# Filler matmuls in the TensorE prologue and final-norm tail to hold the array clock up

A Trainium2 kernel in raw Bass, reviewed for correctness before it was run.

## The reference

~~~python
import jax, jax.numpy as jnp
from jax import lax
import numpy as np
D_MODEL = 1024
BATCH = 1
SEQ = 128
DEPTH = 2
DEC_BATCH = 1
DEC_SEQ = 1024
PAST_LEN = 128
GRID_W = 64
GROUP_W = 256
D_MIX = 4 * GROUP_W
HEAD_DIM = 64
A_HEADS = 4
CHUNK = 128
C_Q_HEADS = 4
C_KV_HEADS = 2
C_GROUPS = C_Q_HEADS // C_KV_HEADS
WINDOW = 128
QBLK = 128
D_HEADS = 4
WIN_R = 8
WIN_C = 16
CONV_W = 3
ROPE_BASE = 10000.0
EPS = 1e-6
NEG = -1e30
SPLIT_SIZES = (GROUP_W, GROUP_W, GROUP_W,
               GROUP_W, GROUP_W, GROUP_W, GROUP_W,
               C_Q_HEADS * HEAD_DIM, C_KV_HEADS * HEAD_DIM, C_KV_HEADS * HEAD_DIM, GROUP_W,
               D_HEADS * HEAD_DIM, D_HEADS * HEAD_DIM, D_HEADS * HEAD_DIM, GROUP_W)
D_IN = 7 * GROUP_W + (C_Q_HEADS + 2 * C_KV_HEADS) * HEAD_DIM + GROUP_W + 3 * D_HEADS * HEAD_DIM + GROUP_W
kernel_name = 'hybrid_diffusion_denoise_step'
def rmsnorm(x, g):
    xf = x.astype(jnp.float32)
    y = xf * lax.rsqrt(jnp.mean(xf * xf, axis=-1, keepdims=True) + EPS)
    return (y * g.astype(jnp.float32)).astype(x.dtype)
def modulate(x, cond, g, w_mod, b_mod):
    mod = jax.nn.silu(cond) @ w_mod + b_mod
    shift, scale, gate = jnp.split(mod[:, None, :], 3, axis=-1)
    return rmsnorm(x, g) * (1 + scale) + shift, gate
def split_proj(p):
    idx = [int(i) for i in np.cumsum(SPLIT_SIZES)[:-1]]
    return jnp.split(p, idx, axis=-1)
def rope1d(x, pos):
    half = x.shape[-1] // 2
    freqs = ROPE_BASE ** (-jnp.arange(half, dtype=jnp.float32) / half)
    ang = pos.astype(jnp.float32)[:, None] * freqs
    cos = jnp.cos(ang)[:, None, :].astype(x.dtype)
    sin = jnp.sin(ang)[:, None, :].astype(x.dtype)
    x1, x2 = x[..., :half], x[..., half:]
    return jnp.concatenate([x1 * cos - x2 * sin, x1 * sin + x2 * cos], axis=-1)
def rope2d(x):
    t = jnp.arange(x.shape[1])
    half = x.shape[-1] // 2
    return jnp.concatenate([rope1d(x[..., :half], t // GRID_W),
                            rope1d(x[..., half:], t % GRID_W)], axis=-1)
def sink_softmax(s, sink):
    s = s.astype(jnp.float32)
    sink = sink.astype(jnp.float32)
    m = jnp.maximum(jnp.max(s, axis=-1, keepdims=True), sink)
    e = jnp.exp(s - m)
    return e / (jnp.sum(e, axis=-1, keepdims=True) + jnp.exp(sink - m))
def chunk_mlp(u, v, w_s, b_s):
    B, T, _ = v.shape
    n = T // CHUNK
    vh = v.reshape(B, n, CHUNK, A_HEADS, HEAD_DIM)
    vf = vh.astype(jnp.float32)
    vh = (vf * lax.rsqrt(jnp.mean(vf * vf, axis=-1, keepdims=True) + EPS)).astype(v.dtype)
    mixed = jnp.einsum('hpq,bnqhd->bnphd', w_s, vh) + b_s.T[None, None, :, :, None]
    return u * mixed.reshape(B, T, GROUP_W)
def short_conv(bg, cg, h, w_conv):
    xc = cg * h
    xp = jnp.pad(xc, ((0, 0), (1, 1), (0, 0)))
    y = w_conv[0] * xp[:, :-2] + w_conv[1] * xp[:, 1:-1] + w_conv[2] * xp[:, 2:]
    return bg * y
def dense_attn(q, k, v, sink):
    B, L, Hkv, G, dh = q.shape
    nb = L // QBLK
    scale = dh ** -0.5
    qb = jnp.moveaxis(q.reshape(B, nb, QBLK, Hkv, G, dh), 1, 0)
    def block(qi):
        s = jnp.einsum('bqhgd,bkhd->bhgqk', qi, k).astype(jnp.float32) * scale
        if sink is None:
            p = jax.nn.softmax(s, axis=-1)
        else:
            p = sink_softmax(s, sink.reshape(Hkv, G)[None, :, :, None, None])
        return jnp.einsum('bhgqk,bkhd->bqhgd', p.astype(v.dtype), v)
    o = lax.map(block, qb)
    return jnp.moveaxis(o, 0, 1).reshape(B, L, Hkv * G * dh)
def window_attn(q, k, v, kc, vc, sink):
    B, T, Hq, dh = q.shape
    nb = T // QBLK
    scale = dh ** -0.5
    qb = q.reshape(B, nb, QBLK, C_KV_HEADS, C_GROUPS, dh)
    pad = ((0, 0), (QBLK, QBLK), (0, 0), (0, 0))
    kp = jnp.pad(k, pad).reshape(B, nb + 2, QBLK, C_KV_HEADS, dh)
    vp = jnp.pad(v, pad).reshape(B, nb + 2, QBLK, C_KV_HEADS, dh)
    kw = jnp.concatenate([kp[:, :-2], kp[:, 1:-1], kp[:, 2:]], axis=2)
    vw = jnp.concatenate([vp[:, :-2], vp[:, 1:-1], vp[:, 2:]], axis=2)
    n = np.arange(nb)[:, None, None]
    p = np.arange(QBLK)[None, :, None]
    j = np.arange(3 * QBLK)[None, None, :]
    kpos = (n - 1) * QBLK + j
    qpos = n * QBLK + p
    mask = jnp.asarray((np.abs(kpos - qpos) <= WINDOW) & (kpos >= 0) & (kpos < T))
    s_loc = jnp.einsum('bnqhgd,bnjhd->bnhgqj', qb, kw).astype(jnp.float32) * scale
    s_loc = jnp.where(mask[None, :, None, None], s_loc, NEG)
    s_ctx = jnp.einsum('bnqhgd,blhd->bnhgql', qb, kc).astype(jnp.float32) * scale
    pr = sink_softmax(jnp.concatenate([s_loc, s_ctx], axis=-1),
                      sink.reshape(C_KV_HEADS, C_GROUPS)[None, None, :, :, None, None]).astype(v.dtype)
    p_loc, p_ctx = pr[..., :3 * QBLK], pr[..., 3 * QBLK:]
    o = (jnp.einsum('bnhgqj,bnjhd->bnqhgd', p_loc, vw)
         + jnp.einsum('bnhgql,blhd->bnqhgd', p_ctx, vc))
    return o.reshape(B, T, Hq * dh)
def neighbourhood_attn(q, k, v, kc, vc, rpb):
    B, T, H, dh = q.shape
    rows = T // GRID_W
    kr = min(WIN_R, rows)
    scale = dh ** -0.5
    qg = q.reshape(B, rows, GRID_W, H, dh)
    kg = k.reshape(B, rows, GRID_W, H, dh)
    vg = v.reshape(B, rows, GRID_W, H, dh)
    cols = np.arange(GRID_W)
    cstart = np.clip(cols - WIN_C // 2, 0, GRID_W - WIN_C)
    col_idx = cstart[:, None] + np.arange(WIN_C)
    dc = col_idx - cols[:, None] + (WIN_C - 1)
    rpb_c = rpb[:, :, dc]
    def one_row(r):
        rs = jnp.clip(r - kr // 2, 0, rows - kr)
        ridx = rs + jnp.arange(kr)
        k_nb = jnp.take(kg, ridx, axis=1)[:, :, col_idx]
        v_nb = jnp.take(vg, ridx, axis=1)[:, :, col_idx]
        qr = lax.dynamic_index_in_dim(qg, r, axis=1, keepdims=False)
        s_loc = jnp.einsum('bchd,brcwhd->bhcrw', qr, k_nb).astype(jnp.float32) * scale
        bias = jnp.transpose(jnp.take(rpb_c, ridx - r + (WIN_R - 1), axis=1), (0, 2, 1, 3))
        s_loc = s_loc + bias[None].astype(jnp.float32)
        s_ctx = jnp.einsum('bchd,blhd->bhcl', qr, kc).astype(jnp.float32) * scale
        s = jnp.concatenate([s_loc.reshape(B, H, GRID_W, kr * WIN_C), s_ctx], axis=-1)
        pr = jax.nn.softmax(s, axis=-1).astype(v.dtype)
        p_loc = pr[..., :kr * WIN_C].reshape(B, H, GRID_W, kr, WIN_C)
        p_ctx = pr[..., kr * WIN_C:]
        return (jnp.einsum('bhcrw,brcwhd->bchd', p_loc, v_nb)
                + jnp.einsum('bhcl,blhd->bchd', p_ctx, vc))
    o = lax.map(one_row, jnp.arange(rows))
    return jnp.moveaxis(o, 0, 1).reshape(B, T, H * dh)
def project(x, cond, g, w_mod, b_mod, w_in):
    h, gate = modulate(x, cond, g, w_mod, b_mod)
    return split_proj(h @ w_in), gate
def branches_ab(parts, w_s, b_s, w_conv):
    au, av, az, bb, bc, bh, bz = parts
    ya = chunk_mlp(au, av, w_s, b_s) * jax.nn.silu(az)
    yb = short_conv(bb, bc, bh, w_conv) * jax.nn.silu(bz)
    return ya, yb
def context_layer(x, c_ctx, g, w_mod, b_mod, w_in, w_out, w_s, b_s, w_conv, sink):
    B, L, _ = x.shape
    parts, gate = project(x, c_ctx[None, :], g, w_mod, b_mod, w_in)
    ya, yb = branches_ab(parts[:7], w_s, b_s, w_conv)
    cq, ck, cv, cz, dq, dk, dv, dz = parts[7:]
    ck = ck.reshape(B, L, C_KV_HEADS, HEAD_DIM)
    cv = cv.reshape(B, L, C_KV_HEADS, HEAD_DIM)
    dk = dk.reshape(B, L, D_HEADS, HEAD_DIM)
    dv = dv.reshape(B, L, D_HEADS, HEAD_DIM)
    yc = dense_attn(cq.reshape(B, L, C_KV_HEADS, C_GROUPS, HEAD_DIM), ck, cv, sink) * jax.nn.silu(cz)
    yd = dense_attn(dq.reshape(B, L, D_HEADS, 1, HEAD_DIM), dk, dv, None) * jax.nn.silu(dz)
    y = jnp.concatenate([ya, yb, yc, yd], axis=-1) @ w_out
    return x + gate * y, ck, cv, dk, dv
def latent_layer(x, c, kc, vc, kd, vd, g, w_mod, b_mod, w_in, w_out, w_s, b_s, w_conv, sink, rpb):
    B, T, _ = x.shape
    parts, gate = project(x, c, g, w_mod, b_mod, w_in)
    ya, yb = branches_ab(parts[:7], w_s, b_s, w_conv)
    cq, ck, cv, cz, dq, dk, dv, dz = parts[7:]
    cq = rope2d(cq.reshape(B, T, C_Q_HEADS, HEAD_DIM))
    ck = rope2d(ck.reshape(B, T, C_KV_HEADS, HEAD_DIM))
    cv = cv.reshape(B, T, C_KV_HEADS, HEAD_DIM)
    yc = window_attn(cq, ck, cv, kc, vc, sink) * jax.nn.silu(cz)
    yd = neighbourhood_attn(dq.reshape(B, T, D_HEADS, HEAD_DIM), dk.reshape(B, T, D_HEADS, HEAD_DIM),
                            dv.reshape(B, T, D_HEADS, HEAD_DIM), kd, vd, rpb) * jax.nn.silu(dz)
    y = jnp.concatenate([ya, yb, yc, yd], axis=-1) @ w_out
    return x + gate * y
def setup_inputs(seed: int = 0) -> dict:
    key = jax.random.key(seed)
    ks = jax.random.split(key, 20)
    nrm = jax.random.normal
    f32 = jnp.float32
    return {
        'x_prompt': nrm(ks[0], (BATCH, SEQ, D_MODEL), f32),
        'x_sample': nrm(ks[1], (DEC_BATCH, DEC_SEQ, D_MODEL), f32),
        'cache_c_k': nrm(ks[2], (DEC_BATCH, DEPTH, PAST_LEN, C_KV_HEADS, HEAD_DIM), f32),
        'cache_c_v': nrm(ks[3], (DEC_BATCH, DEPTH, PAST_LEN, C_KV_HEADS, HEAD_DIM), f32),
        'cache_d_k': nrm(ks[4], (DEC_BATCH, DEPTH, PAST_LEN, D_HEADS, HEAD_DIM), f32),
        'cache_d_v': nrm(ks[5], (DEC_BATCH, DEPTH, PAST_LEN, D_HEADS, HEAD_DIM), f32),
        'c': nrm(ks[6], (DEC_BATCH, D_MODEL), f32),
        'c_ctx': nrm(ks[7], (D_MODEL,), f32),
        'norm_g': 1.0 + 0.02 * nrm(ks[8], (DEPTH, D_MODEL), f32),
        'w_mod': 0.5 * D_MODEL ** -0.5 * nrm(ks[9], (DEPTH, D_MODEL, 3 * D_MODEL), f32),
        'b_mod': 0.02 * nrm(ks[10], (DEPTH, 3 * D_MODEL), f32),
        'w_in': D_MODEL ** -0.5 * nrm(ks[11], (DEPTH, D_MODEL, D_IN), f32),
        'w_out': D_MIX ** -0.5 * nrm(ks[12], (DEPTH, D_MIX, D_MODEL), f32),
        'w_s': CHUNK ** -0.5 * nrm(ks[13], (DEPTH, A_HEADS, CHUNK, CHUNK), f32),
        'b_s': 1.0 + 0.02 * nrm(ks[14], (DEPTH, A_HEADS, CHUNK), f32),
        'w_conv': CONV_W ** -0.5 * nrm(ks[15], (DEPTH, CONV_W, GROUP_W), f32),
        'sink': 0.5 * nrm(ks[16], (DEPTH, C_Q_HEADS), f32),
        'rpb': 0.1 * nrm(ks[17], (DEPTH, D_HEADS, 2 * WIN_R - 1, 2 * WIN_C - 1), f32),
        'final_g': 1.0 + 0.02 * nrm(ks[18], (D_MODEL,), f32),
    }
def reference(x_prompt, x_sample, cache_c_k, cache_c_v, cache_d_k, cache_d_v, c, c_ctx,
              norm_g, w_mod, b_mod, w_in, w_out, w_s, b_s, w_conv, sink, rpb, final_g):
    xp = x_prompt
    xs = x_sample
    ck_list, cv_list, dk_list, dv_list = [], [], [], []
    for l in range(DEPTH):
        xp, ck, cv, dk, dv = context_layer(xp, c_ctx, norm_g[l], w_mod[l], b_mod[l], w_in[l], w_out[l],
                                           w_s[l], b_s[l], w_conv[l], sink[l])
        ck_list.append(ck)
        cv_list.append(cv)
        dk_list.append(dk)
        dv_list.append(dv)
        xs = latent_layer(xs, c, cache_c_k[:, l], cache_c_v[:, l], cache_d_k[:, l], cache_d_v[:, l],
                          norm_g[l], w_mod[l], b_mod[l], w_in[l], w_out[l], w_s[l], b_s[l], w_conv[l],
                          sink[l], rpb[l])
    y_prompt = rmsnorm(xp, final_g)
    y_sample = rmsnorm(xs, final_g)
    state_c_k = jnp.stack(ck_list, axis=1)
    state_c_v = jnp.stack(cv_list, axis=1)
    state_d_k = jnp.stack(dk_list, axis=1)
    state_d_v = jnp.stack(dv_list, axis=1)
    return (y_prompt, y_sample, state_c_k, state_c_v, state_d_k, state_d_v)
_drawn_inputs = setup_inputs
def setup_inputs(seed=0):
    import zlib
    import numpy as np
    out = dict(_drawn_inputs(seed))
    spreads = {}
    factors = {'cache_c_k': 8.0,
     'cache_c_v': 7.693,
     'cache_d_k': 6.697,
     'cache_d_v': 5.416,
     'norm_g': 2.882,
     'b_s': 8.0,
     'sink': 64.0,
     'rpb': 64.0,
     'final_g': 2.874}
    for name, (base, spread) in spreads.items():
        noise = np.random.default_rng([zlib.crc32(name.encode()), seed]).standard_normal(out[name].shape)
        drawn = base * np.exp(spread * noise) if base else spread * noise
        out[name] = __import__('jax').numpy.asarray(drawn.astype(out[name].dtype))
    for name, factor in factors.items():
        out[name] = (out[name] * factor).astype(out[name].dtype)
    return out
~~~

## The kernel before

This version passed the check below.

Parts that the change does not touch are left out, as marked.

~~~python
from collections import namedtuple
from contextlib import ExitStack
import numpy as np
import concourse.bass as bass
from concourse import mybir
F32 = mybir.dt.float32
F32R = mybir.dt.float32r
I32 = mybir.dt.int32
ALU = mybir.AluOpType
ACT = mybir.ActivationFunctionType
AX_X = mybir.AxisListType.X
P = 128
D_MODEL = 1024
DEPTH = 2
SEQ = 128
DEC_SEQ = 1024
T = DEC_SEQ + SEQ
KT = D_MODEL // P
CH = 384
NCH = T // CH
TT = T // P
LT = DEC_SEQ // P
GRID_W = 64
ROWS = DEC_SEQ // GRID_W
WIN_R = 8
WIN_C = 16
HEAD_DIM = 64
EPS = 1e-6
NEG = -1e30
SCALE = HEAD_DIM ** -0.5
ROPE_BASE = 10000.0
TILES = [("ck", 0), ("cv", 0), ("cq", 0), ("cz", 0), ("cq", 1), ("cz", 1),
# ... lines 33 to 36 left out
N_IN = len(TILES)
NO = {x: n for n, x in enumerate(TILES)}
N_TILES = N_IN + KT
STEPS = [(n, c) for c in range(NCH) for n in range(2)] + [(n, c) for n in range(2, N_IN) for c in range(NCH)]
OUT_STEPS = [(f, c) for f in range(KT) for c in range(2)] + [(f, 2) for f in range(KT)]
OUT_0 = len(STEPS)
N_W = N_IN + 2 * KT
COLUMNS = {"au": 0, "av": 256, "az": 512, "bb": 768, "bc": 1024, "bh": 1280, "bz": 1536, "cq": 1792,
           "ck": 2048, "cv": 2176, "cz": 2304, "dq": 2560, "dk": 2816, "dv": 3072, "dz": 3328}
C_HEADS = (0, 2, 1, 3)
COPIED = ("av", "bc", "cq", "ck", "cv", "dv", "dk", "dq")
RSQRT_MAGIC = 0x5F3759DF
QR, QC = 8, 16
KR, KC = QR + WIN_R // 2, 2 * WIN_C
BLK_R = P // KC
N_CG = GRID_W // QC
N_BLK = ROWS // BLK_R
BIAS_CLASS = (0, 1, 1, 2)
N_CLASS = 3
TABLES = 4
S_W = P + KR * KC
PROBS = 4
# ... lines 59 to 62 left out
GROUPS = (("C", 0), ("C", 1), ("D", 0), ("D", 1))
UNITS = [(mixer, i, t, r) for mixer, t in GROUPS for i in range(LT + 1) for r in range(2)]
NU = len(UNITS)
GROUP_U = 2 * (LT + 1)
GROUP_P = LT + 1
# ... lines 68 to 71 left out
N_TABLES = 4 * 2 * N_CLASS
READERS = [[u for u in range(NU) if UNITS[u][0] == "D" and UNITS[u][1] < LT and bias_table(u) == m]
           for m in range(N_TABLES)]
def build(nc, xT, cond, w_mod, w_mod0, b_mod, norm_g, final_g, w_tiles, w_sT, b_s, w_conv, sink, rpb,
          cckT, ccv, cdkT, cdv, ident_c, rope_c, band_c, row_c, col_c, yT, sckT, scvT, sdkT, sdvT):
    with ExitStack() as ctx:
        def sb(name, shape, dt=F32):
            return ctx.enter_context(nc.sbuf_tensor(name, shape, dt))
        def sem(name):
            return ctx.enter_context(nc.semaphore(name))
        x_kept = nc.dram_tensor("x_kept", [P, KT, T], F32, kind="Internal").ap()
# ... lines 83 to 98 left out
        layer_g = sb("layer_g", [P, DEPTH, KT])
        ones = sb("ones", [P, P])
        silu = sb("silu", [P, KT, 2])
        fin_g = sb("fin_g", [P, KT])
# ... lines 103 to 106 left out
        psum = ctx.enter_context(nc.psum_tensor("psum", [P, 8, 512], F32))
# ... lines 108 to 113 left out
        V_CTX, V_CACHE = N_CG * N_BLK, N_CG * N_BLK + 1
# ... lines 115 to 125 left out
        BANK_A = 6
        LAT, CTX = slice(0, DEC_SEQ), slice(DEC_SEQ, T)
# ... lines 128 to 130 left out
        RSTD_BANK = 3
        def norm_sums(tiles):
            for t in tiles:
                last = nc.tensor.matmul(psum[:, BANK_A, t:t + 1], squares[:, t * P:(t + 1) * P], ones[:, 0:1],
                                        start=True, stop=True)
            return last
        def rsqrt(own, settle, out, v, s0, s1):
# ... lines 138 to 153 left out
        consts_in = sem("consts_in")
        x_in = [sem(f"x_in{k}") for k in range(KT)]
        masks_in = sem("masks_in")
        mod_taken = sem("mod_taken")
# ... lines 158 to 161 left out
        wmod_used = sem("wmod_used")
        modrow_ready = sem("modrow_ready")
        modT_ready = sem("modT_ready")
        x_squared = sem("x_squared")
# ... lines 166 to 169 left out
        CONSTS = 4
# ... lines 171 to 176 left out
        each = ["scaled", "h_hi_ready", "h_lo_ready",
                "chunk_done", "free0", "free1", "free2", "cv_in", "tanh_ready",
                "cv_turned", "cv_natural", "dv_turned", "dv_natural", "av_turned", "av_natural", "av_normal",
                "mixed", "mix_read", "ya_ready", "bc_used", "swap_ready", "cos_ready", "rope_ready",
                "zeros_put", "bias_ready", "sink_put",
                "scores_ready", "biased", "expd", "normed", "turned", "copied", "values_ready", "gated",
                "y_hi_ready", "y_lo_ready", "x_chunk", "x_saved", "x_sq", "sq_added",
                "sums_ready", "diag_ready", "rstd_ready"]
        Signals = namedtuple("Signals", both + each)
        for_both = [sem(n) for n in both]
        signals = [Signals(*for_both, *[sem(f"{n}_{layer}") for n in each]) for layer in range(DEPTH)]
        RAW = (w_raw[:, 0], w_raw[:, 1], flat_table[:, 0:D_MODEL].rearrange("p (k n) -> p k n", k=KT),
# ... lines 189 to 257 left out
        BLOCKS = [len(unit_values(u)) for u in range(NU)]
# ... lines 259 to 267 left out
        BANK_S, BANK_O = 3, 7
        MISC = slice(P, 4 * P)
        LAYER_IN = 5
        LAST = DEPTH - 1
# ... lines 272 to 274 left out
        MOD_AT = [8, 10, 11, 13, 16, 17, 18, 19] + [23, 24, 25, 26, 28, 29, 30, 31] + [37, 38, 39, 40, 41, 42, 44, 45]
        SUM_AT = {21: (0, 0), 23: (0, 1), 33: (1, 0), 35: (1, 1), 52: (2, 0), 54: (2, 1)}
        TURN_MOD_AT = {22: (0, 0), 24: (0, 1), 34: (1, 0), 36: (1, 1), 53: (2, 0), 55: (2, 1)}
# ... lines 278 to 289 left out
        S_AT = ({12 + 2 * j: (2 * j, 2 * j + 1) for j in range(9)}
                | {30 + 2 * j: (18 + 2 * j, 19 + 2 * j) for j in range(4)} | {38: (26,)}
                | {42 + 2 * j: (27 + 2 * j, 28 + 2 * j) for j in range(4)} | {50: (35,)})
        V_AT = {s + 2: pairs for s, pairs in S_AT.items()}
        S_STEP = {p: s for s, pairs in S_AT.items() for p in pairs}
# ... lines 295 to 300 left out
        CV_AT = {7 + q: q for q in range(3)}
        DV_AT = {25 + j: (0, j) for j in range(6)} | {37 + j: (1, j) for j in range(6)}
        AV_AT = {46 + q: q for q in range(6)}
        MIX_AT = {56 + q: q for q in range(6)}
        MIX_VISITS = {56: range(3), 58: range(3, 6)}
        ROPE_AT = {6: 0, 9: 1, 15: 2}
        ROPED = (slots[:, 2, LAT], slots[:, 0, LAT], slots[:, 1, LAT])
        ROPE_TILE = (NO["ck", 0], NO["cq", 0], NO["cq", 1])
# ... lines 309 to 320 left out
        V_GROUPS = [range(3 * j, min(3 * j + 3, V_CTX + 1)) for j in range(6)]
        Y_ORDER = [4, 5, 6, 7, 2, 3, 0, 1]
        DONE = {at: g + 1 for g, at in enumerate(STEPS)}
        N_STEPS = OUT_0 + len(OUT_STEPS)
        ENDS = ([DONE[n, NCH - 1] - 1 for n in range(N_IN)] + [OUT_0 + 2 * f + 1 for f in range(KT)]
                + [OUT_0 + 2 * KT + f for f in range(KT)])
        HIGH_AT = {w: ENDS[w - 2] for w in range(2, N_W)}
        OUT_W = [N_IN + f + (KT if c == 2 else 0) for f, c in OUT_STEPS]
        N_SPLIT = 2 * KT
        MAKE_AT = {17: (0, 3), 18: (3, 6), 19: (6, 9), 20: (9, 12), 21: (12, 15), 22: (15, 16)}
        SPREAD = (5, 7, 6)
        SCALED = ((3, 4, 6), (5, 7))
# ... lines 333 to 348 left out
        MOD_W = 2 * D_MODEL
# ... lines 350 to 359 left out
        AHEAD = 3
        HALVES = ([(slice(0, 2 * CH), 0)], pieces(NCH - 1))
        ROW_BANK, TURN_BANK, SUM_BANK = 6, 7, 0
# ... lines 363 to 366 left out
        def sync_start(sp):
# ... lines 368 to 371 left out
            for k in range(KT):
                sp.dma_start(xy[:, k], xT[k]).then_inc(x_in[k], 16)
            for k in range(KT):
                if k >= 3:
# ... lines 376 to 382 left out
        def pool_start(pool):
            low_half(pool, 0, 0)
            pool.wait_ge(pro_norm[0], TT)
            low_half(pool, 0, 1)
            pool.wait_ge(masks_in, 16 * 3)
        def scalar_start(act):
            def copy_row(k):
                act.wait_ge(wmod_used, k + 1)
                if k >= AHEAD:
                    act.wait_ge(modT_ready, k - AHEAD + 1)
                nc.scalar.copy(modrow[:, k % AHEAD], psum[:, ROW_BANK, 0:2 * P]).then_inc(modrow_ready, 1)
            def make_high(k, i):
                act.wait_ge(signals[0].scaled, first_count(k, i))
                for cols, cnd in first_parts(k)[i]:
                    last = nc.scalar.activation(h_hi[:, k, cols], first_scaled[k % 2][:, cols], ACT.Identity,
                                                bias=mods[:, 0, k, cnd:cnd + 1])
                last.then_inc(signals[0].h_hi_ready, 1)
            act.wait_ge(consts_in, 16 * CONSTS)
            nc.scalar.activation(tanh_c, cond_sb, ACT.Tanh, scale=0.5).then_inc(cond_tanh, 1)
            for k in range(KT):
                act.wait_ge(x_in[k], 16)
                if k > 2:
                    act.wait_ge(squares_added, k - 2)
                nc.scalar.activation(square_of(k) if k else squares, xy[:, k], ACT.Square).then_inc(x_squared, 1)
            high_half(act, 0, 0)
            copy_row(0)
            high_half(act, 0, 1)
            copy_row(1)
            copy_row(2)
            def copy_rstd(c):
                act.wait_ge(pro_norm[1], 3 * (c + 1))
                nc.scalar.copy(first_rstd[:, cols_of(c)], psum[:, RSTD_BANK + c, 0:CH]).then_inc(pro_copied, 1)
            copy_rstd(0)
            copy_rstd(1)
            for k in range(KT):
                for i in range(len(first_parts(k))):
                    make_high(k, i)
                    if k == 0 and i == 0:
                        copy_rstd(2)
                if k + AHEAD < KT:
                    copy_row(k + AHEAD)
                if k == KT - 2:
                    act.wait_ge(pro_half, 1)
                    high_half(act, 0, 2, (0,))
        def tensor_start(pe):
            s = signals[0]
            def make_rows(k):
                pe.wait_ge(wmod_in[k % 3], 16 * (k // 3 + 1))
                if k >= 1:
                    pe.wait_ge(modrow_ready, k)
                for i in range(2):
                    for q in range(4):
                        last = nc.tensor.matmul(psum[32 * q:32 * q + 32, ROW_BANK, 0:2 * P], silu_c[:, 4 * i + q, :],
                                                wmod_sb[:, k % 3, (4 * i + q) * 2 * P:(4 * i + q + 1) * 2 * P],
                                                start=(i == 0), stop=(i == 1), skip_group_check=True)
                last.then_inc(wmod_used, 1)
            def turn_row(k):
                pe.wait_ge(modrow_ready, k + 1)
                if k >= 1:
                    pe.wait_ge(mod_taken, k)
                for j in range(2):
                    last = nc.tensor.transpose(psum[:, TURN_BANK, j * P:(j + 1) * P], modrow[:, k % AHEAD, j * P:(j + 1) * P],
                                               ident[:, :])
                last.then_inc(modT_ready, 1)
            def spread(c):
                for t in range(3 * c, 3 * c + 3):
                    pe.wait_ge(pro_norm[0], t + 1)
                    nc.tensor.matmul(psum[:, RSTD_BANK + c, (t % 3) * P:(t % 3 + 1) * P], ones[:, :], diag[:, t],
                                     start=True, stop=True).then_inc(pro_norm[1], 1)
            def project(k, c):
                if c == 0 and k % 4 == 0:
                    pe.wait_ge(s.lo_ready, k // 4 + 1)
                if k == 0 or c != 1:
                    pe.wait_ge(s.h_lo_ready, first_count(k, c if k == 0 else c // 2))
                for n in range(2):
                    if k == 0 and n == 1:
                        pe.wait_ge(pro_copied, c + 1)
                    if k % 4 == 0 and c == 0 and n == 1:
                        pe.wait_ge(s.lo_ready, 2 + k // 4 + 1)
                    for w, h in ((w_hi, h_hi), (w_hi, h_lo), (w_lo, h_hi)):
                        last = nc.tensor.matmul(psum[:, 3 * n + c, 0:CH], w[:, n, k, :], h[:, k, cols_of(c)],
                                                start=(k == 0 and w is w_hi and h is h_hi),
                                                stop=(k == KT - 1 and w is w_lo), skip_group_check=True)
                    if k == KT - 1:
                        last.then_inc(s.chunk_done, 1)
                    if (k, c, n) == (KT // 2 - 1, NCH - 1, 1):
                        last.then_inc(pro_half, 1)
            def sums(c):
                pe.wait_ge(squares_added, KT - 2 + c + 1)
                for t in range(3 * c, 3 * c + 3):
                    nc.tensor.matmul(psum[:, SUM_BANK, t:t + 1], squares[:, t * P:(t + 1) * P], ones[:, 0:1],
                                     start=True, stop=True).then_inc(pro_sums, 1)
            pe.wait_ge(cond_ready, 1)
            pe.wait_ge(pro_ones, 1)
            pe.wait_ge(consts_in, 16 * CONSTS)
            make_rows(0)
            sums(0)
            turn_row(0)
            sums(1)
            sums(2)
            make_rows(1)
            turn_row(1)
            make_rows(2)
            for c in range(NCH):
                spread(c)
            for k in range(KT):
                project(k, 0)
                if k + AHEAD < KT:
                    make_rows(k + AHEAD)
                project(k, 1)
                if k + 2 < KT:
                    turn_row(k + 2)
                project(k, 2)
        def vector_start(dve):
            s = signals[0]
            step = [0]
            def own(ins):
                ins.then_inc(pro_step, 1)
                step[0] += 1
            def settle():
                dve.wait_ge(pro_step, step[0])
            def take_mods(k):
                sums = small[:, 4, 0:4].rearrange("p (j c) -> p j c", j=2)
                src = psum[:, TURN_BANK, 0:2 * P].rearrange("p (j q m) -> p j m q", j=2, q=4)[:, :, 0:2, :]
                dve.wait_ge(modT_ready, k + 1)
                settle()
                nc.vector.tensor_reduce(sums, src, AX_X, ALU.add).then_inc(mod_taken, 1)
                dve.wait_ge(mod_taken, k + 1)
                dst = mods[:, 0].rearrange("p (a k) c -> p a k c", a=3)[:, 0:2, k, :]
                own(nc.vector.tensor_tensor(dst, sums, dst, ALU.add))
                settle()
                own(nc.vector.tensor_scalar(mods[:, 0, KT + k], mods[:, 0, KT + k], 1.0, layer_g[:, 0, k:k + 1],
                                            ALU.add, ALU.mult))
                settle()
            def make_scaled(k, i):
                if k >= 2:
                    dve.wait_ge(s.h_lo_ready, first_count(k - 2, len(first_parts(k - 2)) - 1))
                for cols, cnd in first_parts(k)[i]:
                    last = nc.vector.scalar_tensor_tensor(first_scaled[k % 2][:, cols], xy[:, k, cols],
                                                          mods[:, 0, KT + k, cnd:cnd + 1], first_rstd[:, cols],
                                                          ALU.mult, ALU.mult)
                last.then_inc(s.scaled, 1)
            def make_low(k, i):
                dve.wait_ge(s.h_hi_ready, first_count(k, i))
                for cols, cnd in first_parts(k)[i]:
                    last = nc.vector.scalar_tensor_tensor(h_lo[:, k, cols], first_scaled[k % 2][:, cols],
                                                          mods[:, 0, k, cnd:cnd + 1], h_hi[:, k, cols],
                                                          ALU.add, ALU.subtract)
                last.then_inc(s.h_lo_ready, 1)
            own(nc.vector.memset(silu_c, 0.0))
            nc.vector.memset(ones[:, :], 1.0).then_inc(pro_ones, 1)
            dve.wait_ge(cond_tanh, 1)
            settle()
# ... lines 536 to 573 left out
        def sync_layer(sp, layer):
# ... lines 575 to 614 left out
            for g in range(OUT_0):
# ... lines 616 to 620 left out
                if g == 5:
                    sp.wait_ge(s.chunk_done, 5)
                    sp.dma_start(vD(0)[:, V_CACHE], cdv[layer, :, 0, :]).then_inc(s.cache0_in, 16)
                    if layer > 0:
# ... lines 625 to 672 left out
        def pool_layer(pool, layer, step):
# ... lines 674 to 688 left out
            table_at = {m: S_STEP[READERS[m - TABLES][-1] // 2] for m in range(TABLES, N_TABLES)}
            for g in range(N_STEPS):
                for w in range(2, N_W):
                    if HIGH_AT[w] == g:
# ... lines 693 to 704 left out
                for m, at in table_at.items():
                    if at == g:
                        make_table(m)
                if layer < LAST and g >= N_STEPS - 2:
                    low_half(pool, layer + 1, g - (N_STEPS - 2))
        def scalar_layer(act, layer):
            s = signals[layer]
# ... lines 712 to 717 left out
            def copy_part(n, c):
                part, t = TILES[n]
                act.wait_ge(s.chunk_done, DONE[n, c])
                bank = (3 if n == 1 else 0) + c
                signal = s.cv_in if n == 1 else (s.free0, s.free1, s.free2)[c]
                scale = -SCALE if part[1] == "q" else 1.0
                cols = cols_of(c)
                if part == "dv":
# ... lines 726 to 734 left out
                    first = c * CH // GRID_W
                    src = psum[:, bank, 0:rows * GRID_W].rearrange("p (r c) -> p r c", c=GRID_W)
                    for q in range(N_CG):
                        col = d_keys(q)[1]
                        to = v_group(t, q)[:, first * KC:(first + rows) * KC]
                        last = nc.scalar.copy(to.rearrange("p (r c) -> p r c", c=KC), src[:, :, col:col + KC])
                    if c == NCH - 1:
                        last = nc.scalar.copy(slots[:, dv_pair[t][0], CTX], psum[:, bank, CH - P:CH])
                    last.then_inc(signal, 1)
                    if c == NCH - 1:
                        part_read(s, act, n)
# ... lines 746 to 763 left out
                if part == "dq":
                    for lo, hi in ((0, 6), (6, 8), (8, 12), (12, 16)):
                        if lo * GRID_W // CH != c:
                            continue
                        rg = lo // QR
                        src = psum[:, bank, lo * GRID_W - c * CH:hi * GRID_W - c * CH]
                        to = dst[:, rg * QR * GRID_W:(rg + 1) * QR * GRID_W].rearrange(
                            "p (g r c) -> p g r c", g=N_CG, r=QR)[:, :, lo - rg * QR:hi - rg * QR, :]
                        last = nc.scalar.mul(to.rearrange("p g r c -> p r g c"),
                                             src.rearrange("p (r g c) -> p r g c", g=N_CG, c=QC), scale)
                    if c == NCH - 1:
                        last = nc.scalar.mul(dst[:, CTX], psum[:, bank, CH - P:CH], scale)
                    last.then_inc(signal, 1)
                    return
                nc.scalar.mul(dst[:, cols], psum[:, bank, 0:CH], scale).then_inc(signal, 1)
                if c == NCH - 1 and part in ("ck", "cv", "dk"):
                    if n == 1:
# ... lines 781 to 785 left out
            def tanh_part(n, c):
                part, t = TILES[n]
                act.wait_ge(s.chunk_done, DONE[n, c])
                if c == 0:
                    if (part, t) == ("cz", 1):
# ... lines 791 to 817 left out
            def natural(g):
                if g in CV_AT:
                    q = CV_AT[g]
                    act.wait_ge(s.cv_turned, q + 1)
                    if q == 0:
                        act.wait_ge(s.chunk_done, DONE[0, NCH - 1])
                    nc.scalar.copy(vC[:, 3 * q:3 * q + 3, :], psum[:, BANK_O, MISC].rearrange("p (t d) -> p t d", t=3)
                                   ).then_inc(s.cv_natural, 1)
                if g in DV_AT:
# ... lines 827 to 835 left out
                    nc.scalar.copy(vD(t)[:, blocks[0]:blocks[0] + w, :],
                                   psum[:, BANK_O, P:P + w * P].rearrange("p (b d) -> p b d", d=P)
                                   ).then_inc(s.dv_natural, 1)
                if g in AV_AT:
# ... lines 840 to 843 left out
                    nc.scalar.copy(vA[:, 3 * (q % 3):3 * (q % 3) + 3, P * (q // 3):P * (q // 3) + P],
                                   psum[:, BANK_O, MISC].rearrange("p (t d) -> p t d", t=3)).then_inc(s.av_natural, 1)
            def y_high(c):
                act.wait_ge(s.chunk_done, OUT_0 - 3 + c + 1)
                for k in Y_ORDER:
                    if k >= 4:
# ... lines 850 to 858 left out
            for g, (n, c) in enumerate(STEPS):
# ... lines 860 to 864 left out
                for w in range(2, N_W):
                    if HIGH_AT[w] == g:
                        act.wait_ge(s.chunk_done, g + 1)
                        high_half(act, layer, w, (1,) if (layer, w) == (0, 2) else (0, 1))
                for u in units_of(S_AT.get(g, ())):
# ... lines 870 to 875 left out
            for st, (f, c) in enumerate(OUT_STEPS):
                g = OUT_0 + st
                for w in range(2, N_W):
                    if HIGH_AT[w] == g:
                        act.wait_ge(s.chunk_done, g + 1)
                        high_half(act, layer, w)
                if layer < LAST and st == len(OUT_STEPS) - 2:
                    act.wait_ge(s.chunk_done, g + 1)
                    high_half(act, layer + 1, 0)
                if st == 2:
# ... lines 886 to 901 left out
        def tensor_layer(pe, layer):
            s = signals[layer]
            PASSES = ((w_hi, h_hi), (w_hi, h_lo), (w_lo, h_hi))
            def product(w, k, cols, bank, order, turn):
                a, h = PASSES[turn]
                return nc.tensor.matmul(psum[:, bank, 0:CH], a[:, w % 2, k, :], h[:, k, cols],
                                        start=(turn == 0 and k == order[0]), stop=(turn == 2 and k == order[-1]))
            def scores(p):
                u = 2 * p
                parts = [score_pieces(u), score_pieces(u + 1)]
                for b in range(len(parts[0])):
                    for r in range(2):
                        src, at, width = parts[r][b]
                        last = nc.tensor.matmul(psum[:, unit_bank(u + r), at:at + width], queries(u + r),
                                                src, start=True, stop=True, skip_group_check=True)
                        if b == len(parts[0]) - 1:
                            last.then_inc(s.scores_ready, 1)
            def turn_probs(u):
                pe.wait_ge(s.normed, u + 1)
                for b in range(BLOCKS[u]):
                    last = nc.tensor.transpose(psum[:, unit_bank(u), b * P:(b + 1) * P],
                                               prob[:, u % PROBS, b * P:(b + 1) * P], ident[:, :])
                last.then_inc(s.turned, 1)
            def values(p):
                u = 2 * p
                for b in range(BLOCKS[u]):
                    for r in range(2):
                        q = block_queries(u, b)
                        at = slice(values_at(p).start + q.start, values_at(p).start + q.stop)
                        last = nc.tensor.matmul(psum[64 * r:64 * r + 64, BANK_O, at], unit_values(u + r)[b],
                                                prob[:, (u + r) % PROBS, b * P + q.start:b * P + q.stop], start=(b == 0),
                                                stop=(b == BLOCKS[u] - 1), skip_group_check=True)
                last.then_inc(s.values_ready, 1)
            def turn_rows(sources, signal):
                for b, src in enumerate(sources):
                    last = nc.tensor.transpose(psum[:, BANK_O, (b + 1) * P:(b + 2) * P], src, ident[:, :])
                last.then_inc(signal, 1)
            def mix(q):
                j = q // 3
                for i in range(3):
                    t = 3 * (q % 3) + i
                    for r in range(2):
                        last = nc.tensor.matmul(psum[64 * r:64 * r + 64, BANK_S + q % 3, i * P:(i + 1) * P],
                                                vA[:, t, (2 * j + r) * 64:(2 * j + r + 1) * 64],
                                                wsT[:, 2 * j + r, :], start=True, stop=True,
                                                skip_group_check=True)
                last.then_inc(s.mixed, 1)
            def mod_sums(j, c):
                for q in range(4):
                    last = nc.tensor.matmul(psum[32 * q:32 * q + 32, BANK_O, P:P + 256], ones[:, 0:32],
                                            mod_part[c][:, q * 256:(q + 1) * 256],
                                            start=True, stop=True, skip_group_check=True)
                last.then_inc(s.mod_sum, 1)
            def mod_turn(j, c):
                for f in range(2):
                    last = nc.tensor.transpose(psum[:, BANK_O, (f + 1) * P:(f + 2) * P],
                                               mod_row[f], ident[:, :])
                last.then_inc(s.mod_turned, 1)
# ... lines 960 to 1014 left out
            def sum_tokens(at, lo, hi, adds):
                pe.wait_ge(at.sq_added, adds)
                norm_sums(range(lo, hi)).then_inc(at.sums_ready, 1)
            def sum_last(at):
                pe.wait_ge(at.sq_added, squares_in(len(OUT_STEPS) - 2))
                pe.wait_ge(at.x_sq, len(OUT_STEPS))
                for t in range(6, TT):
                    tokens = slice(t * P, (t + 1) * P)
                    nc.tensor.matmul(psum[:, BANK_A, t:t + 1], squares[:, tokens], ones[:, 0:1], start=True, stop=False)
                    last = nc.tensor.matmul(psum[:, BANK_A, t:t + 1], slots[:, 9 + (KT - 1) % 2, tokens], ones[:, 0:1],
                                            start=False, stop=True)
                last.then_inc(at.sums_ready, 1)
            def spread_tokens(at, lo, hi):
                for t in range(lo, hi):
                    pe.wait_ge(at.diag_ready, t + 1)
                    nc.tensor.matmul(psum[:, SPREAD[t // 3], (t % 3) * P:(t % 3 + 1) * P], ones[:, :],
                                     diag_of(t), start=True, stop=True).then_inc(at.rstd_ready, 1)
            order = range(KT)
            for g, (n, c) in enumerate(STEPS):
# ... lines 1034 to 1042 left out
                for turn in range(3):
                    for at, k in enumerate(order):
# ... lines 1045 to 1062 left out
                        last = product(n, k, cols_of(c), (3 if n == 1 else 0) + c, order, turn)
                last.then_inc(s.chunk_done, 1)
                if g in V_AT:
                    first, last = V_AT[g][0], V_AT[g][-1]
# ... lines 1067 to 1079 left out
                    for p in V_AT[g]:
                        values(p)
                if g in S_AT:
                    first, last = S_AT[g][0], S_AT[g][-1]
                    if first == 0:
                        pe.wait_ge(s.layer_in, 16 * LAYER_IN * (layer + 1))
                        pe.wait_ge(s.rope_ready, 2)
                    if first <= GROUP_P <= last:
                        pe.wait_ge(s.rope_ready, 3)
                    if first == 2 * GROUP_P:
                        part_read(s, pe, NO["dk", 0])
                        for b in range(NCH):
                            part_read(s, pe, NO["dq", 0], b)
                    if first == 3 * GROUP_P:
                        part_read(s, pe, NO["dk", 1])
                        for b in range(NCH):
                            part_read(s, pe, NO["dq", 1], b)
                    for p in S_AT[g]:
                        scores(p)
            order = Y_ORDER
            for st, (f, c) in enumerate(OUT_STEPS):
                w = OUT_W[st]
                if st < 3:
                    pe.wait_ge((s.free0, s.free1, s.free2)[st], N_IN - 1)
                else:
                    pe.wait_ge(s.x_chunk, st - 2)
                for turn in range(3):
                    for at, k in enumerate(order):
                        place = KT * turn + at
                        if place == 18 and st == 16:
                            sum_tokens(s, 0, 6, squares_in(15))
                        if place == 21 and st == 17:
                            spread_tokens(s, 0, 6)
                        if at % 4 == 0 and turn == 0:
                            pe.wait_ge(s.hi_ready, halves_until(layer, w) + at // 4 + 1)
                        if at % 4 == 0 and turn == 2:
                            pe.wait_ge(s.lo_ready, halves_until(layer, w) + at // 4 + 1)
                        if f == 0 and turn == 0:
                            pe.wait_ge(s.y_hi_ready, KT * c + at + 1)
                        if f == 0 and turn == 1:
                            pe.wait_ge(s.y_lo_ready, KT * c + at + 1)
                        last = product(w, k, cols_of(c), st % 3, order, turn)
                last.then_inc(s.chunk_done, 1)
            if layer == LAST:
                sum_last(s)
                spread_tokens(s, 6, TT)
        def vector_layer(dve, layer, told, pending):
            s = signals[layer]
            def tell(ins, signal=s.dve_step):
                ins.then_inc(signal, 1)
                told[signal.name] = told.get(signal.name, 0) + 1
                pending[signal.name] = (signal, told[signal.name])
            def settle():
                for signal, count in pending.values():
                    dve.wait_ge(signal, count)
                pending.clear()
            def make_scaled(to, c, k):
                banks = len(SCALED[c == 2])
                if KT * c + k >= banks:
                    dve.wait_ge(signals[to].h_lo_ready, KT * c + k - banks + 1)
                for cols, cnd in pieces(c):
                    at = part_of(c, cols)
                    last = nc.vector.scalar_tensor_tensor(scaled_at(c, k)[:, at], xy[:, k, cols],
                                                          mods[:, to, KT + k, cnd:cnd + 1], rstd_at(c)[:, at],
                                                          ALU.mult, ALU.mult)
                tell(last, signals[to].scaled)
            def make_low(to, c, k):
                dve.wait_ge(signals[to].h_hi_ready, KT * c + k + 1)
                for cols, cnd in pieces(c):
                    last = nc.vector.scalar_tensor_tensor(h_lo[:, k, cols], scaled_at(c, k)[:, part_of(c, cols)],
                                                          mods[:, to, k, cnd:cnd + 1], h_hi[:, k, cols],
                                                          ALU.add, ALU.subtract)
                last.then_inc(signals[to].h_lo_ready, 1)
            def make_rstd(at, lo, hi):
                dve.wait_ge(at.sums_ready, 1 if lo == 0 else 2)
                norm_rsqrt(tell, settle, lo, hi)
                for t in range(lo, hi):
                    nc.vector.tensor_scalar(diag_of(t), ident[:, :], small[:, 1, t:t + 1], None, ALU.mult
                                            ).then_inc(at.diag_ready, 1)
            def y_of(part, t):
                return xy[:, 2 * "abcd".index(part[0]) + t]
            def multiply(g):
                k = g % KT
                if k == 0 and g > 0:
                    dve.wait_ge(s.mod_sum, 2 * (g // KT))
                dve.wait_ge((s.mod_in0, s.mod_in1)[g % 2], 16 * (g // 2 + 1))
                settle()
                for cnd in range(2):
                    if k == 0:
                        ins = nc.vector.tensor_scalar(mod_part[cnd], mod_rows[g % 2], silu[:, k, cnd:cnd + 1],
# ... lines 1170 to 1175 left out
            def mods_at(g):
                if sum_at(layer, g):
# ... lines 1178 to 1180 left out
                    for f in range(2):
                        last = nc.vector.tensor_copy(mod_row[f], psum[:, BANK_O, (f + 1) * P:(f + 2) * P])
                    tell(last, s.mod_copied)
                if turn_mod_at(layer, g):
# ... lines 1185 to 1188 left out
                    to = dst.rearrange("p (q f) -> p q f", f=2)
                    sums = psum[:, BANK_O, P:P + 256].rearrange("p (f q m) -> p q f m", f=2, q=4)
                    tell(nc.vector.tensor_tensor(to, sums[:, :, :, 0], to, ALU.add), s.mod_read)
                    if j == 2:
                        settle()
                        tell(nc.vector.scalar_tensor_tensor(dst, dst, 1.0, layer_g[:, 1], ALU.add, ALU.mult))
            def rope(j):
# ... lines 1196 to 1198 left out
                if j == 0:
                    dve.wait_ge(s.rope_in, 16 * (layer + 1))
                    dve.wait_ge(s.chunk_done, DONE[0, NCH - 1])
                settle()
                tell(nc.vector.stream_shuffle(swapped, raw, [(i + 16) % 32 for i in range(32)]), s.swap_ready)
# ... lines 1204 to 1209 left out
            def take_part(n, c):
# ... lines 1211 to 1217 left out
                if part[1] == "z":
# ... lines 1219 to 1225 left out
                    return
                dve.wait_ge(s.chunk_done, DONE[n, c])
                told[freed.name] = n - 1
                if part == "bh":
# ... lines 1230 to 1326 left out
            def gate_pair(pair):
                mixer, i, t, _ = UNITS[2 * pair]
                settle()
                y, out = xy[:, (4 if mixer == "C" else 6) + t], psum[:, BANK_O, values_at(pair)]
                if mixer == "D" and i < LT:
                    rg, cg = divmod(i, N_CG)
# ... lines 1333 to 1392 left out
            for st, (f, c) in enumerate(OUT_STEPS):
# ... lines 1394 to 1396 left out
                else:
                    dve.wait_ge((s.x_loaded2, s.x_loaded3)[f % 2], 16 * (f // 2 + 1 + KT // 2 * layer))
                dve.wait_ge(s.chunk_done, g + 1)
                settle()
                for cols, cnd in pieces(c):
# ... lines 1402 to 1440 left out
        with nc.Block() as block:
# ... lines 1442 to 1459 left out
            def _(act):
                scalar_start(act)
                for layer in range(DEPTH):
                    scalar_layer(act, layer)
            @block.tensor
            def _(pe):
                tensor_start(pe)
# ... lines 1467 to 1515 left out
def kernel(x_prompt, x_sample, cache_c_k, cache_c_v, cache_d_k, cache_d_v, c, c_ctx, norm_g, w_mod, b_mod,
# ... lines 1517 to 1561 left out
    args = {k: nc.dram_tensor("in_" + k, v.shape, F32, kind="ExternalInput").ap() for k, v in data.items()}
    args |= {k: nc.dram_tensor("out_" + k, s, F32, kind="ExternalOutput").ap() for k, s in outs.items()}
# ... lines 1564 to 1570 left out
~~~

## The change

TensorE idles while the input tiles arrive and again around the last row norm, and an idle spell drops its clock to half rate. The change adds a helper, `keep_clock`, that waits on a semaphore and then issues a few throwaway matmuls of `ones` by `ones` into a PSUM bank whose contents are not wanted. It is called three times before the first projection and twice in the last layer around `sum_last`, so that the useful matmuls that follow run at full clock. No result is meant to change.

~~~diff
--- before.py
+++ after.py
@@ -423,8 +423,12 @@
                     copy_row(k + AHEAD)
                 if k == KT - 2:
                     act.wait_ge(pro_half, 1)
                     high_half(act, 0, 2, (0,))
+        def keep_clock(bank, signal, count, n):
+            nc.tensor.wait_ge(signal, count)
+            for _ in range(n):
+                nc.tensor.matmul(psum[:, bank, 0:P], ones[:, :], ones[:, :], start=True, stop=True)
         def tensor_start(pe):
             s = signals[0]
             def make_rows(k):
                 pe.wait_ge(wmod_in[k % 3], 16 * (k // 3 + 1))
@@ -474,16 +478,19 @@
                                      start=True, stop=True).then_inc(pro_sums, 1)
             pe.wait_ge(cond_ready, 1)
             pe.wait_ge(pro_ones, 1)
             pe.wait_ge(consts_in, 16 * CONSTS)
+            keep_clock(RSTD_BANK + 2, x_in[KT // 2], 16, 16)
+            keep_clock(RSTD_BANK + 2, x_in[KT - 1], 16, 6)
             make_rows(0)
             sums(0)
             turn_row(0)
             sums(1)
             sums(2)
             make_rows(1)
             turn_row(1)
             make_rows(2)
+            keep_clock(RSTD_BANK + 2, modrow_ready, 2, 4)
             for c in range(NCH):
                 spread(c)
             for k in range(KT):
                 project(k, 0)
@@ -1120,9 +1127,11 @@
                             pe.wait_ge(s.y_lo_ready, KT * c + at + 1)
                         last = product(w, k, cols_of(c), st % 3, order, turn)
                 last.then_inc(s.chunk_done, 1)
             if layer == LAST:
+                keep_clock(BANK_O, s.chunk_done, N_STEPS, 5)
                 sum_last(s)
+                keep_clock(BANK_O, s.sums_ready, 2, 11)
                 spread_tokens(s, 6, TT)
         def vector_layer(dve, layer, told, pending):
             s = signals[layer]
             def tell(ins, signal=s.dve_step):
~~~

## The check

The check is the build for the chip, then a run in the instruction-level simulator with its race detector on. The run must end, and the outputs must be finite and agree with the reference within bounds. The ways it can end:

A. it passes
B. a data race: two accesses to the same memory (SBUF, PSUM or DRAM) that nothing orders, a PSUM bank conflict among them
C. a semaphore race: a wait that different increments can meet, or an increment or clear that is not ordered with a wait and can change what the wait sees
D. deadlock or hang: instructions wait on each other for ever, whether the build finds the cycle, the simulator stops, or the run times out
E. NaN or inf turns up in an output or on the way
F. wrong values: finite, but they differ from the reference by more than the check allows
G. a read of memory that was never written or still holds another tile's data, or an access out of bounds
H. the build refuses the kernel: no space, an operand or instruction that the hardware rules do not allow, or a check of the builder such as low-precision accumulation
I. the chip stops the program with an error

## The review, before the run

**What each call does.** `keep_clock` issues `n` fp32 matmuls, `ones.T @ ones`, each with `start=True, stop=True`. Each writes 128.0 into columns 0:128 of the given bank on all 128 partitions. Operand shapes are legal and the output fits one bank. `ones` is set once by `memset(ones[:, :], 1.0)`, and the PE waits for `pro_ones` before any call.

**Prologue, bank 5 (`RSTD_BANK + 2`).**
- Rows use bank 6, transposes bank 7 and sums bank 0. `spread(c)` uses banks 3 to 5.
- Bank 5's first real writer is `spread(2)`, on the same engine and later, with `start=True`. Its first shown reader is `copy_rstd(2)`, which waits `pro_norm[1]` at 9. Every filler is therefore overwritten before the read.
- `project` touches bank 5 only after `pro_copied`.
- No accumulation group is open in bank 5 when the filler clears its written-bits.

**Prologue waits.**
- `x_in[4]` and `x_in[7]` each receive one DMA increment of 16. The x loads in `sync_start` carry no wait on the PE.
- `modrow_ready >= 2` was already awaited by `turn_row(1)`.
- No deadlock or ambiguous increment appears here.

**Tail waits.**
- `s.chunk_done` for layer 1 gets one increment per step, so it reaches `N_STEPS` on the PE's last product.
- `s.sums_ready` gets one from `sum_tokens` and one from `sum_last`, which makes 2.
- Both are the PE's own increments and are already issued, so the PE cannot hang on them. They also say nothing about what VectorE has finished.

**Tail, bank 7 (`BANK_O`).** This is the doubtful place.
- `BANK_S, BANK_O = 3, 7` names the attention output bank, which is idle by now. But `SPREAD = (5, 7, 6)` puts the broadcast reciprocal norms in banks 5, 7 and 6.
- At `st == 17`, `spread_tokens(s, 0, 6)` writes t = 3, 4, 5 into bank 7, columns 0:384. Columns 0:128 are the norms of tokens 384 to 511, the same columns that the filler replaces with 128.0.
- VectorE appears to read these norms straight from PSUM. `make_scaled` takes `rstd_at(c)`, and `SCALED = ((3, 4, 6), (5, 7))` avoids banks 5 and 7 for exactly the chunks whose norms are there. The last layer's final scaling of chunk 1 should read the same bank.

**What orders that read before the filler.**
- In the out loop the PE's only wait that tracks VectorE's residual steps is `pe.wait_ge(s.x_chunk, st - 2)`. At st = 23 that is 21, so VectorE is known to have added the residual of st = 20 and nothing later.
- The first tail `keep_clock` comes before `sum_last`'s waits on `sq_added` and `x_sq`.
- The norms of chunk 1 are ready only near the end of st = 17. Eight tiles for each of chunks 0 and 1 make 16 scalings, at about half a microsecond each.
- To be covered, all bank-7 reads must precede the 21st `x_chunk` increment, which leaves about three VectorE steps. Spreading the scalings over steps 17 to 23, or leaving some for the tail, puts reads after it.
- Those reads are then unordered with the five fillers, and possibly with the eleven after `sum_last`. That is a write against a read of the same columns, and also a PE/VectorE bank collision.
- The final-scaling lines are left out, so an early burst that finishes in time remains possible. Banks 3 and 4 look free in this tail and would not raise the question.

**If VectorE always read later.** If every read came after `rstd_ready` 9, the overwrite would be ordered and the outputs of tokens 384 to 511 would be finite but wrong. An unordered read is likelier.

**Other points checked.** `sum_last` uses bank 6, as does `spread_tokens(s, 6, TT)`, so neither overlaps the filler. The filler values are finite, and no group is open in bank 7.

Least trust: `keep_clock(BANK_O, s.chunk_done, N_STEPS, 5)`.

Chances: A 0.36, B 0.52, C 0.01, D 0.02, E 0.01, F 0.05, G 0.01, H 0.02, I 0.00.

Forecast: B

## The result

The version failed with a data race.

~~~text
PsumBankConflict: PSUM bank conflict (core 0): PE WRITE(psum) and the earlier DVE READ(psum) both use PSUM bank 7, partitions 0-31, and nothing orders them: the earlier instruction is DVE instruction #1387 and engine PE is only synchronized with DVE instructions through #1373. Two engines may not access one 2048-byte PSUM bank within the same 32-partition quadrant at the same time, reads included and whether or not their bytes overlap (here partitions 0-127 on DVE and 0-127 on PE): the bank is one single-ported RAM per partition and the hardware does not arbitrate. On trn2 the NEFF runs to completion and NRT reports TRAINIUM_NC_ERROR_TYPE_PSUM_COLLISION (NRT_EXEC_COMPLETED_WITH_ERR, code 1004), a colliding read can return corrupted data and a colliding Activation or DVE write is mostly dropped; measured for every pairing of a PE write, an Activation read or write and a DVE read or write in one block, clean across quadrants and across banks. Order the two with a semaphore wait, or put them on different banks. (neuron-cc's scheduler fences such pairs, in a pass concourse does not run; Tile serializes the accesses to each PSUM bank.)
Prior Instruction I-14186 : DVE TensorScalarPtr wait:S[x_chunk_1]>=23 out=[dt.float32@slots_set+11904:[[12672, 128], [1, 384]]] in=[dt.float32@xy_set+8448:[[9216, 128], [1, 384]], dt.float32@fin_g_set+7:[[8, 128], [1, 1]], dt.float32@psum_set+3584:[[4096, 128], [1, 384]]] op0=AluOpType.mult reverse0=False op1=AluOpType.mult reverse1=False apply_transpose=False is_tensor_scalar_addr=False is_scalar_tensor_tensor=True is_tensor_tensor_scan=False negate_second_output=False  update:S[y_scaled]++1
Current Instruction I-11286 :  PE Matmult wait:S[chunk_done_1]>=108 out=[dt.float32@psum_set+3584:[[4096, 128], [1, 128]]] in=[dt.float32@ones_set:[[128, 128], [1, 128]], dt.float32@ones_set:[[128, 128], [1, 128]]] start_tensor_calc=True stop_tensor_calc=True tile_size=(128, 128) tile_position=(0, 0) 
~~~

## The repair

A later version passed the same check. Against the failing version:

~~~diff
--- before.py
+++ after.py
@@ -487,18 +487,20 @@
             sums(1)
             sums(2)
             make_rows(1)
             turn_row(1)
             make_rows(2)
             keep_clock(RSTD_BANK + 2, modrow_ready, 2, 4)
             for c in range(NCH):
                 spread(c)
             for k in range(KT):
+                if k == KT - 1:
+                    keep_clock(ROW_BANK, modrow_ready, KT, 8)
                 project(k, 0)
                 if k + AHEAD < KT:
                     make_rows(k + AHEAD)
                 project(k, 1)
                 if k + 2 < KT:
                     turn_row(k + 2)
                 project(k, 2)
         def vector_start(dve):
             s = signals[0]
@@ -1122,21 +1124,21 @@
                         if at % 4 == 0 and turn == 2:
                             pe.wait_ge(s.lo_ready, halves_until(layer, w) + at // 4 + 1)
                         if f == 0 and turn == 0:
                             pe.wait_ge(s.y_hi_ready, KT * c + at + 1)
                         if f == 0 and turn == 1:
                             pe.wait_ge(s.y_lo_ready, KT * c + at + 1)
                         last = product(w, k, cols_of(c), st % 3, order, turn)
                 last.then_inc(s.chunk_done, 1)
             if layer == LAST:
-                keep_clock(BANK_O, s.chunk_done, N_STEPS, 5)
+                keep_clock(BANK_S + 1, s.chunk_done, N_STEPS, 5)
                 sum_last(s)
-                keep_clock(BANK_O, s.sums_ready, 2, 11)
+                keep_clock(BANK_S + 1, s.sums_ready, 2, 11)
                 spread_tokens(s, 6, TT)
         def vector_layer(dve, layer, told, pending):
             s = signals[layer]
             def tell(ins, signal=s.dve_step):
                 ins.then_inc(signal, 1)
                 told[signal.name] = told.get(signal.name, 0) + 1
                 pending[signal.name] = (signal, told[signal.name])
             def settle():
                 for signal, count in pending.values():
~~~

## Which parts matter

Each of these was run through the same check:

- only the part of the repair at lines 496 to 496 (from `project(k, 0)`) of the failing version: failed with a data race, as before
- only the part of the repair at lines 1131 to 1133 (from `keep_clock(BANK_O, s.chunk_done, N_STEPS, 5)`) of the failing version: passed the check

## Why

The fault shown is the bank given to the first tail call, `keep_clock(BANK_O, s.chunk_done, N_STEPS, 5)`; the second, `keep_clock(BANK_O, s.sums_ready, 2, 11)`, was given the same bank. `BANK_O` is 7. That was the attention output bank, but in the last layer it is not idle, because `SPREAD = (5, 7, 6)` puts the broadcast reciprocal norms of tokens 384 to 767 there. `spread_tokens(s, 0, 6)` writes them during `st == 17`, and VectorE then reads them straight from PSUM while it scales the output.

**The two instructions.**
- The DVE read takes `psum_set+3584`, and 7 × 512 = 3584, so it is bank 7, columns 0 to 383.
- Its other input is `xy_set+8448`. With 1152 tokens per tile, 8448 = 7 × 1152 + 384, which is tile k = 7, chunk 1. `fin_g_set+7` agrees. It is a final scaling, and it increments `y_scaled`.
- The PE write waits `chunk_done_1>=108`. `N_STEPS` is 84 + 24 = 108, so it comes from the first tail call. It writes columns 0 to 127 of the same bank.

**Why nothing orders them.** In the out loop the PE waits `pe.wait_ge(s.x_chunk, st - 2)`. At the last step, st = 23, that is 21. The DVE read itself waits `x_chunk_1>=23`, so it lies after two more counts of that semaphore. This fits the message: the PE is synchronized through DVE instruction #1373, and the read is #1387.

The wait inside `keep_clock` does not help. `chunk_done` is incremented by the PE's own products, so reaching 108 tells the PE nothing about VectorE beyond what its earlier waits told it. The waits on `sq_added` and `x_sq` stand in `sum_last`, after the first filler burst.

Before the change the PE had no reason to touch bank 7 again. The last spread, for tokens 768 and up, goes to bank 6, and `sum_last` also uses bank 6. The reads therefore needed no later fence.

**The repair.** Replacing `BANK_O` by `BANK_S + 1`, which is bank 4, removes the fault. Applied alone, that part passed the check. It is a cure, not a silencing: the fillers no longer share a bank with the norms, and they no longer overwrite columns 0 to 127 of them with 128.0. In this tail the products use banks 0 to 2, the sums bank 6 and the spreads 5, 7 and 6.

The added `keep_clock(ROW_BANK, modrow_ready, KT, 8)` before `project(k, 0)` has nothing to do with it. Applied alone, it left the data race as before. The three prologue calls in bank 5 are unchanged by the repair, and the run that passed contained them.

**Not settled.** The deciding part moved both tail calls together, so no run shows whether the second call conflicted too. It comes after `sum_last`, whose waits may already cover the reads. An alternative is to make the PE wait for the `y_scaled` count of the last bank-7 read before the first burst. That would order the pair but delay the fillers, and it would hang if that read itself waits for `sum_last`, which the left-out lines do not show (not run).

## On a chip

Yes, if the two meet in time: the Trainium skill's PSUM page says hardware does not arbitrate two engines on one bank and quadrant, so the run would end with status 1004 and the colliding read could return wrong data. Apart from the collision, the code shows that a filler landing before the read replaces the norms of tokens 384 to 511 with 128.0, so the outputs of those tokens scaled after it would be finite and wrong.

## The review in hindsight

The review was right, and the step that decided it was setting `SPREAD = (5, 7, 6)` against `BANK_S, BANK_O = 3, 7`: the name says attention output, but in the last layer's tail the bank holds norms that are still being read. It then counted the PE's knowledge, "At st = 23 that is 21", and noted that the tail waits are on the PE's own increments. The tool's `x_chunk_1>=23` on the read closes exactly the gap it left open, since the final-scaling lines are left out. It also named bank 4 among the banks that look free, which is what the repair uses.

The suggestion that the eleven fillers after `sum_last` might also conflict remains unshown.

## What to carry to other kernels

When throwaway work is given a "free" PSUM bank, list every use of that bank number at that point of the program, including uses through tables such as `SPREAD`, not only those under the constant's name. Then find the last access, read or write, on each other engine and check that the writer waits, directly or through a chain of waits, for a count that is not reached before that access has finished. Check too that the next access by another engine waits for the throwaway work. A wait on a count that the writer's own engine alone increments adds no order against the other engines.
